# A change to a kernel

A Trainium2 kernel in Tile. Each change is traced through the code before it is run; then its result is given, and at the end why.

## The inputs

From the reference program:

~~~python
D_MODEL = 1024
BATCH = 1
SEQ = 1024
DEPTH = 2
GRID_W = 64
CTX_LEN = 256
EPS = 1e-6
D_FF = 4 * D_MODEL
N_MOD = 6
NA_HEADS = 8
NA_HEAD_DIM = D_MODEL // 16
NA_WIDTH = NA_HEADS * NA_HEAD_DIM
NA_KH = 8
NA_KW = 16
LRU_WIDTH = D_MODEL // 2
LRU_HEADS = 8
LRU_BLOCK = LRU_WIDTH // LRU_HEADS
LRU_CONV = 4
LRU_C = 8.0
GLA_HEADS = 4
GLA_DK = D_MODEL // 16
GLA_DV = D_MODEL // 8
GLA_KEY = GLA_HEADS * GLA_DK
GLA_VAL = GLA_HEADS * GLA_DV
GLA_RANK = 16
GLA_TAU = 16.0
GLA_CHUNK = 64
GQA_HEADS = 8
GQA_KV_HEADS = 2
GQA_HEAD_DIM = D_MODEL // 16
GQA_Q = GQA_HEADS * GQA_HEAD_DIM
GQA_KV = GQA_KV_HEADS * GQA_HEAD_DIM
Q_BLOCK = 128
ROPE_THETA = 10000.0
EVEN_IN = 3 * NA_WIDTH + 2 * LRU_WIDTH
EVEN_SPLITS = (NA_WIDTH, 2 * NA_WIDTH, 3 * NA_WIDTH, 3 * NA_WIDTH + LRU_WIDTH)
ODD_IN = 2 * GLA_KEY + 2 * GLA_VAL + 2 * GLA_RANK + GQA_Q + 2 * GQA_KV
kernel_name = 'hybrid_natten_rglru_gla_gqa_prefix'
F32 = jnp.float32
~~~

The reference program's inputs, by name, type and shape:

~~~text
x: float32 [1, 1024, 1024]
c: float32 [1, 1024]
ctx: float32 [1, 256, 1024]
c_ctx: float32 [1024]
norm1_w: float32 [2, 1024]
norm2_w: float32 [2, 1024]
w_mod: float32 [2, 1024, 6144]
b_mod: float32 [2, 6144]
w_ff1: float32 [2, 1024, 4096]
w_ff2: float32 [2, 4096, 1024]
w_in_even: float32 [1, 1024, 2560]
na_rpb: float32 [1, 8, 15, 31]
lru_conv_w: float32 [1, 4, 512]
lru_conv_b: float32 [1, 512]
lru_wa: float32 [1, 2, 8, 64, 64]
lru_ba: float32 [1, 2, 512]
lru_wx: float32 [1, 2, 8, 64, 64]
lru_bx: float32 [1, 2, 512]
lru_lambda: float32 [1, 2, 512]
w_out_even: float32 [1, 1024, 1024]
w_in_odd: float32 [1, 1024, 2336]
gla_wa2: float32 [1, 2, 16, 256]
gla_ba: float32 [1, 2, 256]
gla_norm_w: float32 [1, 128]
gqa_q_norm_w: float32 [1, 64]
gqa_k_norm_w: float32 [1, 64]
w_out_odd: float32 [1, 1024, 1024]
final_norm_w: float32 [1024]
~~~

## The kernel

This version passes the check below. Parts that the changes do not touch are left out, as marked.

~~~python
from contextlib import ExitStack
from itertools import chain
import numpy as np
import concourse.bass as bass
import concourse.tile as tile
from concourse import mybir
from concourse._compat import with_exitstack
F32 = mybir.dt.float32
F32R = mybir.dt.float32r
I32 = mybir.dt.int32
AF = mybir.ActivationFunctionType
OP = mybir.AluOpType
PSUM = bass.MemoryType.PSUM
DRAM = bass.MemoryType.DRAM
D = 1024
NL = 1024
NC = 256
KT = 8
EPS = 1e-6
NEG = -1e30
CH = [(0, 512), (512, 512), (1024, 256)]
R_N1, R_N2, R_FN, R_CW, R_CB, R_BA, R_BX, R_LAM, R_GB, R_QN, R_KN, R_END = (
    0, 16, 32, 40, 56, 60, 68, 76, 84, 88, 89, 90)
class Emit:
    def __init__(self, ctx, tc, A, out, dbg):
# ... lines 26 to 28 left out
        self.cp = e(tc.tile_pool(name="const", bufs=1))
        self.sp = e(tc.tile_pool(name="slots", bufs=45))
        self.fp = e(tc.tile_pool(name="stage", bufs=2))
        self.tp = e(tc.tile_pool(name="temps", bufs=6))
        self.yp = e(tc.tile_pool(name="tiny", bufs=12))
        self.pp = e(tc.tile_pool(name="psum", bufs=8, space=PSUM))
        self.dp = e(tc.tile_pool(name="scratch", bufs=1, space=DRAM))
# ... lines 36 to 40 left out
    def mark(self, s):
        if 'mark' in self.dbg:
            self.dbg['mark'](s)
    def nm(self, s):
        self.n += 1
        return f"{s}{self.n}"
    def S(self, shape, dt=F32, name="s"):
        return self.sp.tile(shape, dt, name=self.nm(name), tag="s", padded_shape=None)
    def T(self, shape, dt=F32, name="t"):
        return self.tp.tile(shape, dt, name=self.nm(name), tag="t")
    def Y(self, shape, name="y"):
        return self.yp.tile(shape, F32, name=self.nm(name), tag="y")
    def C(self, shape, dt=F32, name="c"):
        return self.cp.tile(shape, dt, name=self.nm(name))
    def P(self, shape=(128, 512)):
        return self.pp.tile(list(shape), F32, name=self.nm("ps"), tag="ps")
    def w_plan(self, items):
        self.wplan += items
    def w_dma(self, i):
        key, ap, shape = self.wplan[i]
        st = self.fp.tile([128] + list(shape), F32, name=self.nm("wst"), tag="ws")
        self.nc.sync.dma_start(st, ap)
        self.wstate[i] = (st, shape)
# ... lines 64 to 70 left out
            def later():
                yield
                self.nc.vector.tensor_tensor(lo, st, hi.bitcast(F32), op=OP.subtract)
# ... lines 74 to 77 left out
    def w_ahead(self, n_split, n_dma):
        end = len(self.wplan)
        while self.wsp < min(end, self.wpos + n_split):
            self.w_load(self.wsp + 1)
            self.w_split(self.wsp)
            self.wsp += 1
        self.w_load(min(self.wsp + n_dma, self.wpos + n_split + n_dma))
    def w_load(self, upto):
        while self.wd < min(len(self.wplan), upto):
            self.w_dma(self.wd)
            self.wd += 1
    def w_take(self, key, n_split=1, n_dma=2):
        assert self.wplan[self.wpos][0] == key, (key, self.wplan[self.wpos][0])
        i = self.wpos
        self.w_ahead(1, 0)
        self.wpos += 1
        self.w_ahead(n_split, n_dma)
        return self.wstate.pop(i)
    def mm3(self, ps, w, u, start, stop):
        t = self.nc.tensor
        t.matmul(ps, w[0], u[0], start=start, stop=False)
        t.matmul(ps, w[0], u[1], start=False, stop=False)
        t.matmul(ps, w[1], u[0], start=False, stop=stop)
    def split(self, hi, lo, src, scale=None):
        if scale is None:
            self.nc.scalar.copy(hi, src)
            self.nc.vector.tensor_tensor(lo, src, hi.bitcast(F32), op=OP.subtract)
        else:
            self.nc.scalar.activation(hi, src, AF.Copy, scale=scale)
            self.nc.vector.scalar_tensor_tensor(lo, src, scale, hi.bitcast(F32),
                                                op0=OP.mult, op1=OP.subtract)
class Act:
    def __init__(self, E, nk, ctx=True):
        self.E, self.t, self.nk = E, {}, nk
    def tile(self, k, c):
        key = (k, c) if c < 2 else (k // 2, 2)
        if key not in self.t:
            shape = [128, 2, 512] if c < 2 else [128, 2, 2, 256]
            self.t[key] = self.E.S(shape, F32R, name="act")
        return self.t[key]
    def part(self, k, c, i):
        t = self.tile(k, c)
        return t[:, i, :] if c < 2 else t[:, k % 2, i, :]
    def both(self, k, c, lo=0, n=None):
        n = n or CH[c][1]
        return self.part(k, c, 0)[:, lo:lo + n], self.part(k, c, 1)[:, lo:lo + n]
class Res:
    def __init__(self, E, nk, ctx=True):
        self.lat = [E.S([128, 1024], name="hl") for _ in range(nk)]
        self.ctx = [E.S([128, 4, 256], name="hc") for _ in range((nk + 3) // 4)] if ctx else None
    def part(self, k, c):
        return self.lat[k][:, c * 512:c * 512 + 512] if c < 2 else self.ctx[k // 4][:, k % 4, :]
def setup(E):
    nc, A = E.nc, E.A
    E.ident = E.C([128, 128], name="ident")
# ... lines 133 to 136 left out
    E.cs = E.C([128, 8, 32], name="cs")
    nc.gpsimd.memset(E.cs, 0.0)
    E.eps = E.C([128, 1], name="eps")
    nc.vector.memset(E.eps, EPS)
    E.one = E.C([128, 1], name="one")
    nc.vector.memset(E.one, 1.0)
    E.mhalf = E.C([128, 1], name="mhalf")
# ... lines 144 to 146 left out
    E.ones = E.C([128, 128], F32R, name="ones")
# ... lines 148 to 152 left out
    E.mod = [E.C([128, 6, 8, 2], name=f"mod{l}") for l in range(2)]
    E.gain = {}
# ... lines 155 to 157 left out
    def put(r, n, ap):
        nc.sync.dma_start(rows[r:r + n, :], ap)
# ... lines 160 to 173 left out
    E.par = E.C([128, R_END], name="par")
    E.bm = E.C([128, 96], name="bm")
    return rows, brow
def params_turn(E, rows, brow):
    nc = E.nc
    ps = E.P()
    nc.tensor.transpose(ps[:, :R_END], rows, E.ident[:R_END, :R_END])
    nc.tensor.transpose(ps[:, 128:224], brow, E.ident[:96, :96])
    nc.vector.tensor_copy(E.par, ps[:, :R_END])
    nc.vector.tensor_copy(E.bm, ps[:, 128:224])
class Mods:
    def __init__(self, E, passes, ahead):
        self.E, self.plan, self.ahead = E, [p + (k,) for p in passes for k in range(KT)], ahead
        self.got, self.n = [], 0
# ... lines 188 to 201 left out
        E, nc = self.E, self.E.nc
# ... lines 203 to 241 left out
def make_gain(E, l, which, a, b):
    r, j = ((R_N1, 1), (R_N2, 4))[which]
    if (l, which) not in E.gain:
        E.gain[l, which] = E.C([128, 8, 2], name="gain")
    g = E.gain[l, which]
    for v in range(2):
        E.nc.vector.scalar_tensor_tensor(g[:, a:b, v], E.mod[l][:, j, a:b, v], 1.0,
                                         E.par[:, r + 8 * l + a:r + 8 * l + b], op0=OP.add, op1=OP.mult)
def mod_part(E, src, r, u, k, c, gain, shift, pool=False):
    nc = E.nc
    v = 0 if c < 2 else 1
    f = E.T([128, CH[c][1]])
    hi, lo = u.part(k, c, 0), u.part(k, c, 1)
    nc.vector.scalar_tensor_tensor(f, src, gain[:, k, v:v + 1], r, op0=OP.mult, op1=OP.mult)
    nc.scalar.activation(hi, f, AF.Identity, bias=shift[:, k, v:v + 1])
    if pool:
        nc.scalar.activation(f, f, AF.Identity, bias=shift[:, k, v:v + 1])
    yield
    yield
    if pool:
        nc.gpsimd.tensor_tensor(lo, f, hi.bitcast(F32), op=OP.subtract)
    else:
        nc.vector.scalar_tensor_tensor(lo, f, shift[:, k, v:v + 1], hi.bitcast(F32), op0=OP.add, op1=OP.subtract)
    yield
def start(E):
    nc = E.nc
    E.h_d = E.dp.tile([8, 128, 1280], F32, name="h_d")
# ... lines 269 to 318 left out
    for i in range(2):
        nc.sync.dma_start(E.h_d[i * 4:i * 4 + 4, :, 1024:1280].rearrange("k p t -> p k t"), raw.ctx[i])
def proj_fm(E, w, u, cs, done):
    for c in cs:
        n = CH[c][1]
        ps = E.P()
        for k in range(KT):
            E.mm3(ps[:, :n], (w[0][:, k, :], w[1][:, k, :]), u.both(k, c), k == 0, k == KT - 1)
            if k % 2 and k < KT - 1:
                yield
        g = done(c, n, ps)
        if g is not None:
            E.bg.append(g)
        yield
def col_units(key, ap, c0, n):
    return [((key, i), ap[:, c0 + i * 128:c0 + i * 128 + 128].rearrange("(k p) o -> p k o", p=128), [8, 128])
            for i in range(n)]
def run(g):
    while True:
        try:
            next(g)
        except StopIteration as e:
            return e.value
def tick(E):
    now, E.bg = E.bg, []
    now = [g for g in now if next(g, "end") != "end"]
    E.bg = now + E.bg
def store(E, dst, src, lag=4):
    def g():
        for _ in range(lag):
            yield
        E.nc.sync.dma_start(dst, src)
    E.bg.append(g())
def flush(E):
    while E.bg:
        tick(E)
def pipe(gens, gap):
    live, n, todo = [], 0, list(gens)
    while live or todo:
        if todo and n % gap == 0:
            live.append(todo.pop(0))
        live = [g for g in live if next(g, "end") != "end"]
        n += 1
        yield
def drain(g):
    for _ in g:
        pass
# ... lines 366 to 383 left out
    E.n8 = E.C([128, 8], name="n8")
    E.p4 = E.C([128, 8], name="p4")
    nc.vector.tensor_scalar(E.n8, s, -8.0, None, op0=OP.mult)
    nc.vector.tensor_scalar(E.p4, s, 4.0, None, op0=OP.mult)
    E.gw = []
# ... lines 389 to 399 left out
def lru_tile(E, j, xl, gl, ct, o_d):
# ... lines 401 to 416 left out
    R, I, A, CD = ([E.S(sh, name="lru") for _ in range(2)] for sh in ([128, 1024],) * 3 + ([128, 4, 256],))
# ... lines 418 to 468 left out
def na_bias_setup(E):
    nc = E.nc
    d = E.dp.tile([128, 135], F32, name="rpb_d")
# ... lines 472 to 477 left out
    E.rpb_d = d
    E.m1 = E.C([128, 64], name="m1")
    nc.sync.dma_start(E.m1, E.A["k_na_mask"])
    E.m2 = E.S([128, 640], name="m2")
# ... lines 482 to 512 left out
def na_head_mask(E, hd, i):
    nc, raw, b2 = E.nc, hd["b1"], hd["b2"]
    if i < 2:
        m2 = E.m2.rearrange("p (e c) -> p e c", c=64)[:, 5 * i:5 * i + 5]
        nc.gpsimd.tensor_tensor(b2[:, 5 * i:5 * i + 5], raw[:, 3 + 5 * i:8 + 5 * i], m2, op=OP.add)
    else:
        r = raw[:, 8 * i - 16:8 * i - 8]
        nc.gpsimd.tensor_tensor(r, r, E.m1[:, None, :].to_broadcast([128, 8, 64]), op=OP.add)
NA_T0 = [0, 0, 0, 1, 2, 3, 4, 4]
NA_NT = [4, 4, 5, 5, 5, 5, 4, 4]
NA_E0 = [7, 5, 0, 0, 0, 0, 3, 1]
class AttnUnit:
    def __init__(self, E, qs, pieces, vtiles, soft, groups, o_ps, fin=None):
        self.E, self.qs, self.pieces, self.vtiles, self.soft = E, qs, pieces, vtiles, soft
        self.groups, self.o_ps, self.fin = groups, o_ps, fin
        self.nt = len(vtiles)
        self.nb = (self.nt + 3) // 4
    def scores(self):
        E, nc = self.E, self.E.nc
# ... lines 532 to 544 left out
    def exp(self):
        for i, s in enumerate(self.ss):
            self.E.nc.scalar.activation(s, s, AF.Exp, bias=self.nm, accum_out=self.st[:, 5 + i:6 + i])
    def norm(self):
        nc, st = self.E.nc, self.st
        if len(self.ss) > 1:
            nc.vector.tensor_tensor(st[:, 5:6], st[:, 5:6], st[:, 6:7], op=OP.add)
        nc.vector.reciprocal(st[:, 7:8], st[:, 5:6])
        for s, n in zip(self.ss, self.groups):
            nc.gpsimd.tensor_tensor(s, s, st[:, 7:8].to_broadcast([128, n]), op=OP.mult)
        self.cols = [s[:, o:o + 128] for s, n in zip(self.ss, self.groups) for o in range(0, n, 128)]
        self.pts = []
    def turn(self, b):
        E, nc = self.E, self.E.nc
        m = min(4, self.nt - 4 * b)
        ps = E.P()
        for t in range(m):
            nc.tensor.transpose(ps[:, t * 128:t * 128 + 128], self.cols[4 * b + t], E.ident)
        pt = E.S([128, m, 2, 128], F32R, name="pt")
        src = ps[:, :m * 128].rearrange("p (t q) -> p t q", q=128)
        nc.scalar.copy(pt[:, :, 0], src)
        nc.vector.tensor_tensor(pt[:, :, 1], src, pt.bitcast(F32)[:, :, 0], op=OP.subtract)
        self.pts.append(pt)
    def values(self):
        o_ps = self.o_ps()
        for t in range(self.nt):
            self.E.nc.tensor.matmul(o_ps, self.vtiles[t], self.pts[t // 4][:, t % 4].rearrange("p a q -> p (a q)"),
                                    start=t == 0, stop=t == self.nt - 1, skip_group_check=True)
def run_attention(E, units, fill=None, lag=3):
    live = [None] * (lag + 3)
    later = []
    units = iter(units)
    while True:
# ... lines 578 to 583 left out
        if a:
            a.norm()
        if u:
            u.nm = u.nm()
        if later:
            later.pop(0)()
        if live[-1] and live[-1].fin:
            later += [lambda: None, live[-1].fin()]
        if b:
# ... lines 593 to 598 left out
        tick(E)
        if fill is not None:
            next(fill, None)
def attn_out(E, ps, parity, dst, flip=False):
    nc = E.nc
    a = slice(64 * parity, 64 * parity + 64)
# ... lines 605 to 617 left out
    def __init__(self, E):
        self.E, self.ps = E, None
    def part(self, i):
        def f():
            if self.ps is None:
                self.ps = self.E.P()
            return self.ps[:, i * 256:i * 256 + 256]
        return f
# ... lines 626 to 634 left out
    def soft(pss, ss, st):
        (pa, pb), (s,) = pss, ss
        nc.vector.tensor_tensor_reduce(out=s[:, :na], in0=pa[:, :na], in1=bias[:, :na], scale=1.0, scalar=NEG,
                                       op0=OP.add, op1=OP.max, accum_out=st[:, 0:1])
        nc.vector.tensor_scalar(s[:, na + 256:], pb[:, 256:512], 1.0, None, op0=OP.mult, op1=OP.max,
                                accum_out=st[:, 2:3])
        nc.vector.tensor_tensor_reduce(out=s[:, na:na + 256], in0=pb[:, :256], in1=bias[:, na:], scale=1.0,
                                       scalar=st[:, 0:1], op0=OP.add, op1=OP.max, accum_out=st[:, 1:2])
        def neg():
            nc.vector.tensor_scalar(st[:, 3:4], st[:, 1:2], st[:, 2:3], -1.0, op0=OP.max, op1=OP.mult)
            return st[:, 3:4]
        return neg
    vt = [hd["v"][:, t] for t in range(t0, t0 + nt)] + [hd["x"][:, 3, i * 128:i * 128 + 128] for i in range(2)]
    return AttnUnit(E, q, keys, vt, soft, [na + 512], o_ps, fin)
def na_ctx_unit(E, m, hd, o_ps, fin):
    nc = E.nc
    q = tuple(hd["x"][:, i, m * 128:m * 128 + 128] for i in range(2))
    def soft(pss, ss, st):
        nc.vector.tensor_scalar(ss[0], pss[0][:, :256], 1.0, None, op0=OP.mult, op1=OP.max, accum_out=st[:, 2:3])
        def neg():
            nc.vector.tensor_scalar(st[:, 3:4], st[:, 2:3], -1.0, None, op0=OP.mult)
            return st[:, 3:4]
        return neg
    vt = [hd["x"][:, 3, i * 128:i * 128 + 128] for i in range(2)]
    return AttnUnit(E, q, [[hd["x"][:, 2]]], vt, soft, [256], o_ps, fin)
def na_attention(E, qk_d, v_d, O, head, fill=None):
    heads = {0: head}
    for i in range(4):
        na_head_mask(E, heads[0], i)
    ol = {}
    def head_units(h):
# ... lines 666 to 669 left out
        def fin(pair, m):
            def f():
                rows = slice(par * 64, par * 64 + 64)
                if m < 8:
                    attn_out(E, pair.ps, par, ol[j][0][rows, (m - 1) * 128:(m + 1) * 128], True)
                else:
                    attn_out(E, pair.ps, par, ol[j][1][rows, :])
                return lambda: rest(m)
            return f
        def rest(m):
            if par == 1 and m in (3, 7, 9):
                c = (3, 7, 9).index(m)
                src = ol[j][0][:, c * 512:c * 512 + 512] if c < 2 else ol[j][1]
                E.split(O.part(j, c, 0), O.part(j, c, 1), src)
        for m in range(8):
            if m == 2 and h + 1 < 8:
                heads[h + 1] = na_head_load(E, h + 1, qk_d, v_d)
            if m >= 4 and h + 1 < 8:
                na_head_mask(E, heads[h + 1], m - 4)
            if m % 2 == 0:
# ... lines 690 to 692 left out
        for m in range(2):
            yield na_ctx_unit(E, m, hd, pair.part(m), fin(pair, 9) if m else None)
    run_attention(E, (g for h in range(8) for g in head_units(h)), fill)
def mixer0_plan(E):
    wi = E.A["w_in_even"][0]
    for nm, c0, j in M0_ORDER:
        if nm == "v":
            for i in range(2):
                E.w_plan([((nm, j, i), wi[i * 512:(i + 1) * 512, c0:c0 + 256].rearrange("(k p) o -> p k o", p=128),
                           [4, 256])])
        else:
            E.w_plan([((nm, j), wi[:, c0:c0 + 128].rearrange("(k p) o -> p k o", p=128), [8, 128])])
    out_plan(E, E.A["w_out_even"][0], 4, 0, (0, 2, 1))
# ... lines 706 to 708 left out
MODS_FROM = 1
def mixer0(E, u, st):
    nc = E.nc
    o_d = [E.dp.tile([4, 128, 2, n], F32, name=E.nm("o_d")) for _, n in CH]
    qk_d = [[E.dp.tile([2, 128, 1280], F32, name=E.nm("qk_d")) for _ in range(4)] for _ in range(2)]
    v_d = E.dp.tile([2, 10, 128, 512], F32, name="v_d")
    xg = {}
    E.lrus = []
    def step_lru(n=1):
        for _ in range(n):
            while E.lrus and next(E.lrus[0], "end") == "end":
                E.lrus.pop(0)
    def sink(nm, j):
# ... lines 722 to 725 left out
        def done(c, n, ps):
            if nm in "xg":
                i = "xg".index(nm)
                dst = xg[j][i][:, c * 512:c * 512 + 512] if c < 2 else xg[j][2][:, i]
                if nm == "x":
# ... lines 731 to 733 left out
            else:
                t = E.S([128, 2, n], F32R, name="qks")
                hi, lo, src = t[:, 0], t[:, 1], ps[:, :n]
                if nm == "q" and c < 2:
                    hi, lo = (a.rearrange("p (r q) -> p r q", q=64)[:, :, ::-1] for a in (hi, lo))
                    src = src.rearrange("p (r q) -> p r q", q=64)
                E.split(hi, lo, src, 0.125 if nm == "q" else None)
                store(E, qk_d["qk".index(nm)][j][:, :, CH[c][0]:CH[c][0] + n].rearrange("i p t -> p i t"),
                      t.bitcast(F32))
        return done
    first = [E.w_take(M0_ORDER[i][::2], 1 - i, 2) for i in range(2)]
    acc = {}
    for half in range(2):
        for c in range(3):
            n = CH[c][1]
            for k in range(4 * half, 4 * half + 4):
                for i in range(2):
                    if k == 0:
                        acc[i, c] = E.P()
                    E.mm3(acc[i, c][:, :n], (first[i][0][:, k], first[i][1][:, k]), u.both(k, c), k == 0, k == KT - 1)
        next(st, None)
    for i, (nm, _, j) in enumerate(M0_ORDER[:2]):
        done = sink(nm, j)
        for c in range(3):
            done(c, CH[c][1], acc.pop((i, c)))
    del first
    next(st, None)
    lru_setup(E)
# ... lines 762 to 779 left out
    for nm, c0, j in M0_ORDER[2:]:
        for i, _ in enumerate(values(j) if nm == "v" else proj_fm(E, E.w_take((nm, j), 2, 2), u, range(3), sink(nm, j))):
            tick(E)
            step_lru(i % 2)
            if nm in "qk" and j >= MODS_FROM:
                step(mods)
        if nm == "g":
            E.lrus.append(lru_tile(E, j, *xg.pop(j), o_d))
# ... lines 788 to 795 left out
    O = Act(E, 4)
    def load(t, c):
        for k in range(4) if c < 2 else (0, 2):
            nc.sync.dma_start(t.tile(k, c).bitcast(F32),
                              o_d[c][k] if c < 2 else o_d[c][k:k + 2].rearrange("k p i t -> p k i t"))
    res = []
    def rest():
        drain(mods)
        yield from out_early(E, 0, (0, 2, 1), load)
        for _ in range(9):
            yield
        flush(E)
        yield from load_res(E, res)
    fill = rest()
    na_attention(E, qk_d, v_d, O, head, fill)
    drain(fill)
    return O, res[0]
def load_res(E, res, ctx=True):
    h = Res(E, 8, ctx)
    res.append(h)
    nc = E.nc
    for k in range(8):
        nc.sync.dma_start(h.lat[k], E.h_d[k, :, 0:1024])
        yield
    if ctx:
        for i in range(2):
            nc.sync.dma_start(h.ctx[i], E.h_d[i * 4:i * 4 + 4, :, 1024:1280].rearrange("k p t -> p k t"))
            yield
def twice(g):
    while next(g, "end") != "end":
        next(g, None)
        yield
def step(g, n=1):
    for _ in range(n):
        if g is not None:
            next(g, None)
def out_plan(E, w, early, late, cs):
    for k0, keys in ((early, [("we", c) for c in cs]), (late, ["wo"])):
        rows = w[k0 * 128:(k0 + 4) * 128].rearrange("(k p) o -> p k o", p=128)
        for key in keys:
            E.w_plan([((key, i), rows[:, :, i * 256:i * 256 + 256], [4, 256]) for i in range(4)])
def out_early(E, l, cs, load):
    nc = E.nc
    gate = E.mod[l][:, 2]
    def put(ps, both, n, c):
        m = CH[c][1]
        nc.scalar.activation(both[:, 1], ps[:, :m], AF.Copy, scale=gate[:, n, int(c == 2):int(c == 2) + 1])
        yield
        yield
        nc.gpsimd.tensor_tensor(both[:, 0], both[:, 0], both[:, 1], op=OP.add)
        for _ in range(4):
            yield
        nc.sync.dma_start(E.h_d[n, :, CH[c][0]:CH[c][0] + m], both[:, 0])
    todo = [(c, n) for c in cs for n in range(8)]
    got = []
    def fetch(i):
        while len(got) < min(i, len(todo)):
            c, n = todo[len(got)]
            t0, m = CH[c]
            got.append(E.S([128, 2, m], name="he"))
            nc.sync.dma_start(got[-1][:, 0], E.h_d[n, :, t0:t0 + m])
    E.w_ahead(1, 1)
    for i, (c, n) in enumerate(todo):
        m = CH[c][1]
        if n == 0:
            O = Act(E, 4)
            load(O, c)
            yield
            yield
            yield
        if n % 2 == 0:
            w = E.w_take((("we", c), n // 2), 1, 1)
        fetch(i + 2)
        ps = E.P()
        o = n % 2 * 128
        for k in range(4):
            E.mm3(ps[:, :m], (w[0][:, k, o:o + 128], w[1][:, k, o:o + 128]), O.both(k, c), k == 0, k == 3)
            if k == 1 or k == 2 and c < 2:
                yield
        E.bg.append(put(ps, got[i], n, c))
        got[i] = None
        yield
def out_proj(E, l, O, h, c, W, fill, norm):
    nc = E.nc
    gate = E.mod[l][:, 2]
    v = 0 if c < 2 else 1
    m = CH[c][1]
    for n in range(8):
        if n // 2 not in W:
            W[n // 2] = E.w_take(("wo", n // 2), 1, 2)
        w, o = W[n // 2], n % 2 * 128
        ps = E.P()
        for k in range(4):
            E.mm3(ps[:, :m], (w[0][:, k, o:o + 128], w[1][:, k, o:o + 128]), O.both(k, c), k == 0, k == 3)
            if k == 1:
                step(fill, 2)
        if n:
            step(norm)
        nc.vector.scalar_tensor_tensor(h.part(n, c), ps[:, :m], gate[:, n, v:v + 1], h.part(n, c),
                                       op0=OP.mult, op1=OP.add)
        step(fill, 2)
def rms_bcast(E, tiles, n, ones, inv, lag=3):
    nc = E.nc
    acc = None
    for t in tiles:
        q = E.T([128, n])
        nc.scalar.activation(q, t, AF.Square)
        if acc is None:
            acc = q
        else:
            nc.vector.tensor_tensor(acc, acc, q, op=OP.add)
        yield
    sq = E.S([128, 2, n], F32R, name="sq")
    E.split(sq[:, 0], sq[:, 1], acc)
    for _ in range(lag):
        yield
    ps = E.P()
    for i in range(2):
        nc.tensor.matmul(ps[:, :n], ones, sq[:, i], start=i == 0, stop=i == 1)
    yield
    r = E.T([128, n])
    nc.scalar.activation(r, ps[:, :n], AF.Sqrt, bias=E.eps, scale=inv)
    nc.vector.reciprocal(r, r)
    yield
    return r
def norm_mod(E, h, u, c, gain, shift):
    nc = E.nc
    n = CH[c][1]
    acc = None
    for k in range(KT):
        q = E.T([128, n])
        nc.scalar.activation(q, h.part(k, c), AF.Square)
        if acc is None:
            acc = q
        else:
            nc.vector.tensor_tensor(acc, acc, q, op=OP.add)
        yield
    for _ in range(2):
        yield
    ps = E.P()
    m = n // 128
    for i in range(m):
        nc.tensor.matmul(ps[:, i:i + 1], acc[:, i * 128:i * 128 + 128], E.one, start=True, stop=True)
    st = E.Y([128, 8], name="nst")
    nc.vector.tensor_scalar(st[:, 0:m], ps[:, 0:m], 1.0 / D, EPS, op0=OP.mult, op1=OP.add)
    nc.gpsimd.tensor_tensor(st[:, 4:4 + m], st[:, 0:m], E.mhalf.to_broadcast([128, m]), op=OP.pow)
    for _ in range(3):
        yield
    r = E.P()
    for i in range(m):
        nc.tensor.transpose(r[:, i * 128:i * 128 + 128], st[:, 4 + i:5 + i].to_broadcast([128, 128]), E.ident)
    yield
    yield from pipe([mod_part(E, h.part(k, c), r[:, :n], u, k, c, gain, shift) for k in range(KT)], 1)
def ff_ops(cs, G=2, lead=False):
    ops = []
    n = 32 // G
    for g in range(n):
        for c in cs:
            ops.append((1, g, c))
            prev = (g, cs[cs.index(c) - 1]) if c != cs[0] else (g - 1, cs[-1])
            if prev[0] >= 0:
                ops.append((2,) + prev)
    ops.append((2, n - 1, cs[-1]))
    if lead:
        a, b = cs
        ops = [(1, 0, a), (1, 1, a), (2, 0, a), (1, 0, b), (2, 1, a), (1, 1, b), (2, 0, b),
               (1, 2, a), (2, 1, b)] + [o for o in ops if o[1] > 1 and o != (1, 2, a)]
    if len(cs) == 3:
        a, b, c = cs
        g, h = n - 2, n - 1
        ops = [o for o in ops if o[1] < g and o != (2, g - 1, c)] + [
            (1, g, a), (2, g - 1, c), (1, g, b), (2, g, a), (1, h, a), (2, g, b), (1, h, b), (2, h, a),
            (1, g, c), (1, h, c), (2, h, b), (2, g, c), (2, h, c)]
    return ops
def ff_plan(E, l, ops, G=2):
    w1, w2 = E.A["w_ff1"][l], E.A["w_ff2"][l]
    seen = set()
    for kind, g, _ in ops:
        if (kind, g) in seen:
            continue
        seen.add((kind, g))
        for i in range(g * G, g * G + G):
            if kind == 1:
                ap, shape = w1[:, i * 128:(i + 1) * 128].rearrange("(k p) o -> p k o", p=128), [8, 128]
            else:
                ap, shape = w2[i * 128:(i + 1) * 128, :], [1024]
            E.w_plan([((f"w{kind}", l, i), ap, shape)])
def ff(E, l, u, h, ops, G=2, fill=None, after=None, slow=None):
    nc = E.nc
    gate = E.mod[l][:, 5]
    hid, W = {}, {}
    fills = [fill] if fill is not None else []
    left = {}
    for o in ops:
        left[o[2]] = left.get(o[2], 0) + (o[0] == 2)
    pace = 3
    def tick(n):
        for _ in range(n):
            while fills and next(fills[0], "end") == "end":
                fills.pop(0)
    def ff1(g, c):
        n = CH[c][1]
        for i in range(G):
            w = W[1, g][i]
            ps = E.P()
            for k in range(KT):
                E.mm3(ps[:, :n], (w[0][:, k], w[1][:, k]), u.both(k, c), k == 0, k == KT - 1)
            r = E.T([128, n])
            nc.scalar.activation(r, ps[:, :n], AF.Relu)
            nc.gpsimd.tensor_tensor(r, r, r, op=OP.mult)
            t = (E.S if c < 2 else E.T)([128, 2, n], F32R, name="hid")
            E.split(t[:, 0], t[:, 1], r)
            hid[g, c, i] = t
            tick(2 * pace + 1 if c < 2 else pace)
            if c < 2:
                step(slow)
    def ff2(g, c):
        n = CH[c][1]
# ... lines 1014 to 1024 left out
        for i in range(G):
            del hid[g, c, i]
    last = {o[:2]: i for i, o in enumerate(ops)}
    def need(i):
        if i < len(ops) and ops[i][:2] not in W:
            kind, g, _ = ops[i]
            E.w_ahead(G, 0)
            W[kind, g] = [E.w_take((f"w{kind}", l, g * G + j), 0, 0) for j in range(G)]
            E.w_load(E.wpos + 2)
    need(0)
    for i, (kind, g, c) in enumerate(ops):
        need(i + 1)
        if i + 4 > len(ops):
            E.w_ahead(i + 4 - len(ops), 2)
        (ff1, ff2)[kind - 1](g, c)
        if last[kind, g] == i:
            del W[kind, g]
        left[c] -= kind == 2
        if kind == 2 and left[c] == 0 and after is not None:
            fills.append(after(c))
            pace = 1
    return fills
O_GQ, O_GK, O_GV, O_GG, O_LR, O_Q, O_K, O_V = 0, 256, 512, 1024, 1536, 1568, 2080, 2208
def gqa_setup(E):
    nc = E.nc
    b = E.T([128, 128])
    nc.vector.memset(b, 0.0)
    for h in range(2):
        nc.vector.memset(b[h * 64:h * 64 + 64, h * 64:h * 64 + 64], 1.0)
    E.blk = E.C([128, 128], F32R, name="blk")
    nc.vector.tensor_copy(E.blk, b)
# ... lines 1056 to 1076 left out
    def soft(pss, ss, st):
        for i in range(3):
            n = 512 if i < 2 else 256
            dst = ss[0][:, i * 512:i * 512 + 512] if i < 2 else ss[1]
            nc.vector.tensor_scalar(dst, pss[i][:, :n], 1.0, None, op0=OP.mult, op1=OP.max,
                                    accum_out=st[:, i:i + 1])
        nc.vector.tensor_tensor(st[:, 3:4], st[:, 0:1], st[:, 1:2], op=OP.max)
        def neg():
            nc.vector.tensor_scalar(st[:, 4:5], st[:, 3:4], st[:, 2:3], -1.0, op0=OP.max, op1=OP.mult)
            return st[:, 4:5]
        return neg
    vt = [vl[:, t] for t in range(8)] + [vc[:, t] for t in range(2)]
    return AttnUnit(E, qs, pieces, vt, soft, [1024, 256], o_ps, fin)
def gqa_load(E, q_d, h):
    j, o = h // 2, (h % 2) * 64
    q = []
    for i in range(2):
        t = E.S([128, 1024], F32R, name="qst")
        for z in range(2):
            E.nc.sync.dma_start(t.bitcast(F32)[z * 64:z * 64 + 64], q_d[j][i, o:o + 64, :])
        q.append(t)
    return q
def gqa_attention(E, q_d, q0, kl, kc, vl, vc, O, fill=None):
    heads = {0: q0}
    ol = {}
    def units():
        for h in range(8):
# ... lines 1104 to 1107 left out
            for m in range(8):
                if m == 2 and h + 1 < 8:
                    heads[h + 1] = gqa_load(E, q_d, h + 1)
                if m % 2 == 0:
# ... lines 1112 to 1114 left out
    def fin(pair, m, j, par):
        def f():
            attn_out(E, pair.ps, par, ol[j][par * 64:par * 64 + 64, (m - 1) * 128:(m + 1) * 128])
            return lambda: rest(m, j, par)
        return f
    def rest(m, j, par):
        if par == 1 and m % 4 == 3:
            c = m // 4
            E.split(O.part(j, c, 0), O.part(j, c, 1), ol[j][:, c * 512:c * 512 + 512])
    run_attention(E, units(), fill)
def gla_dir(E, d, j, R):
    nc = E.nc
# ... lines 1127 to 1132 left out
    for c in range(3):
        n = CH[c][1]
        ps = E.P()
        nc.tensor.matmul(ps[:, :n], R["wa2"][:, d, j * 128:j * 128 + 128], part(R["lr"], R["lrc"], c),
                         start=True, stop=True)
        nc.scalar.activation(part(el, ec, c), ps[:, :n], AF.Abs, bias=b)
        nc.vector.tensor_scalar(part(gl, gc, c), ps[:, :n], b, 0.0, op0=OP.add, op1=OP.min)
# ... lines 1140 to 1183 left out
    def batch(chs):
        m = len(chs)
        ps = E.P()
        for i, ch in enumerate(chs):
# ... lines 1188 to 1194 left out
        for i, ch in enumerate(chs):
            for h in range(2):
                nc.tensor.matmul(pu[64 * h:64 * h + 64, i * 128:i * 128 + 128],
                                 kt[:, i * 128 + 64 * h:i * 128 + 64 * h + 64],
                                 v[ch][:, (2 * j + h) * 128:(2 * j + h) * 128 + 128], start=True, stop=True)
        yield
        t = E.T([128, 512])
# ... lines 1202 to 1204 left out
        for i, ch in enumerate(chs):
            n = order.index(ch) + 1
            new = t[:, i * 128:i * 128 + 128]
            if n == 10:
# ... lines 1209 to 1219 left out
def gla_out(E, c, head, R):
# ... lines 1221 to 1224 left out
    for d in range(2):
        ps = E.P()
        for i in range(4):
            ch = c * 4 + i
            nc.tensor.matmul(ps[:, i * 128:i * 128 + 128], R["kin", d][:, ch * 128:ch * 128 + 128],
                             R["qz", d][h][:, ch * 128:ch * 128 + 128], start=True, stop=True)
        pss.append(ps)
    yield
# ... lines 1233 to 1242 left out
    for i in range(4):
        ch = c * 4 + i
        for d in range(2):
            nc.tensor.matmul(po[:, i], R["qz", d][h][:, ch * 128:ch * 128 + 128], R["ss", d][:, ch],
                             start=d == 0, stop=False)
        for d in range(2):
            nc.tensor.matmul(po[:, i], att[:, d, i], v[ch][:, head * 128:head * 128 + 128], start=False, stop=d == 1)
    yield
    st = E.Y([128, 8], name="gst")
# ... lines 1252 to 1271 left out
def mixer1_plan(E):
    wi = E.A["w_in_odd"][0]
    def unit(key, c0, n=128):
        E.w_plan([(key, wi[:, c0:c0 + n].rearrange("(k p) o -> p k o", p=128), [8, n])])
    def values(nm, j):
        for i in range(2):
            c0 = (O_GV if nm == "gv" else O_GG) + j * 256
            E.w_plan([((nm, j, i), wi[i * 512:i * 512 + 512, c0:c0 + 256].rearrange("(k p) o -> p k o", p=128),
                       [4, 256])])
    at = {"k": O_K, "v": O_V, "q": O_Q, "gk": O_GK, "gq": O_GQ}
    for nm, j in M1_ORDER:
        if nm in ("gv", "gg"):
            values(nm, j)
        elif nm != "lr":
            unit((nm, j), at[nm] + j * 128)
    out_plan(E, E.A["w_out_odd"][0], 0, 4, (0, 1))
def mixer1(E, u, norms):
# ... lines 1289 to 1293 left out
    q_d = [E.dp.tile([2, 128, 1024], F32, name=E.nm("q_d")) for _ in range(4)]
    k_d = E.dp.tile([2, 128, 1280], F32, name="k_d")
    sg_d = E.dp.tile([2, 8, 128, 256], F32, name="sg_d")
    o_d = E.dp.tile([2, 4, 128, 2, 512], F32, name="go_d")
    wq, wk = E.par[:, R_QN:R_QN + 1], E.par[:, R_KN:R_KN + 1]
    def spill(dst, c, n, scale=None):
        def put(f):
            t = E.S([128, 2, n], F32R, name="qkst")
            E.split(t[:, 0], t[:, 1], f, scale)
            store(E, dst[:, :, CH[c][0]:CH[c][0] + n].rearrange("i p t -> p i t"), t.bitcast(F32))
        return put
    def k_done(c, n, ps):
        return head_norm(E, ps, n, wk, c, cosin if c < 2 else None, spill(k_d, c, n))
    v_d = E.dp.tile([2, 128, 10, 128], F32, name="gv_d")
# ... lines 1308 to 1322 left out
    def q_done(j):
        return lambda c, n, ps: head_norm(E, ps, n, wq, c, cosin, spill(q_d[j], c, n, 0.125))
    def drive(main, side=None, per=1):
        for _ in main:
            tick(E)
            step(side, per)
    def token_major(w, t, done):
        c, o = (t // 4, (t % 4) * 128) if t < 8 else (2, (t - 8) * 128)
        ps = E.P()
        for k in range(KT):
            E.mm3(ps[:, :256], u.both(k, c, o, 128), (w[k // 4][0][:, k % 4], w[k // 4][1][:, k % 4]),
                  k == 0, k == KT - 1)
            if k == 3:
                yield
        done(t, ps[:, :256])
        yield
    def gates(w, j, c):
        def done(t, ps):
            g = E.T([128, 2, 128])
            nc.scalar.activation(g, ps.rearrange("p (h v) -> p h v", v=128), AF.Silu)
            nc.gpsimd.tensor_tensor(g, g, R["gn"][:, None, :].to_broadcast([128, 2, 128]), op=OP.mult)
            store(E, sg_d[j, t], g.rearrange("p h v -> p (h v)"))
        for t in range(4 * c, 4 * c + 4):
            yield from token_major(w, t, done)
    def ev(dst, cdst=None):
        def f(c, n, ps):
            nc.scalar.copy(dst[:, c * 512:c * 512 + 512] if c < 2 else cdst, ps[:, :n])
        return f
    def norm_steps():
        while norms:
            if next(norms[0], "end") == "end":
                norms.pop(0)
            yield
    R = {"sg_d": sg_d, "o_d": o_d, "kg": {}, "qg": {}, "kgc": {}, "v": {}}
# ... lines 1357 to 1373 left out
    R["qg"][0] = E.S([128, 1024], name="qg")
    first = []
    for i, key in enumerate(M1_ORDER[:M1_FIRST]):
        if key[0] == "gg":
            first.append([E.w_take(key + (z,), 1, 0) for z in range(2)])
        else:
            first.append(E.w_take(key, 1 if i + 1 < M1_FIRST else 0, 0))
    E.w_load(E.wpos + 2)
    side = norm_steps()
    for c in (0, 2, 1):
        drive(proj_fm(E, first[0], u, [c], v_done), side, 2)
        if c < 2:
            drive(gates(first[1], 0, c), side, 2)
            drive(proj_fm(E, first[2], u, [c], ev(R["qg"][0])), side, 2)
        while len(norms) > (0, 0, 1)[c]:
            step(side)
    del first
    def low_rank():
        for c in range(3):
            n = CH[c][1]
            ps = E.P()
            for k in range(KT):
                g = k % 4
                for i in range(2):
                    nc.tensor.matmul(ps[32 * g:32 * g + 32, :n], wlr[:, k], u.part(k, c, i).bitcast(F32),
                                     start=k < 4 and i == 0, stop=k >= 4 and i == 1)
            nc.scalar.copy(R["lr"][:, c * 512:c * 512 + 512] if c < 2 else R["lrc"], ps[:, :n])
            yield
    def values(j):
        if j == 0:
            vt.extend(E.S([128, 2, 512], name="vtok") for _ in range(5))
            R["v"].update({t: vt[t // 2][:, t % 2] for t in range(10)})
        wv = [E.w_take(("gv", j, i)) for i in range(2)]
        def done(t, ps):
            nc.scalar.copy(R["v"][t][:, j * 256:j * 256 + 256], ps)
        for t in (8, 9, 0, 1, 2, 3, 4, 5, 6, 7):
            yield from token_major(wv, t, done)
    cut = M1_ORDER.index(("gv", 1))
    def unit(nm, j):
        if nm == "gv":
# ... lines 1414 to 1416 left out
        if nm == "gg":
            w = [E.w_take((nm, j, i), 1, 2) for i in range(2)]
            return chain(gates(w, j, 0), gates(w, j, 1))
        w = E.w_take((nm, j), 2 if (nm, j) in M1_ORDER[:cut] else 1)
        if nm == "gk":
# ... lines 1422 to 1433 left out
    def gla():
        for j in range(2):
            while j and not ready:
                yield
            yield from pipe([gla_dir(E, d, j, R) for d in range(2)], 2)
            if j == 0:
                R["att"] = E.S([128, 2, 4, 128], name="att")
                nc.gpsimd.memset(R["att"], 0.0)
            yield from pipe([gla_out(E, c, 2 * j + h, R) for h in range(2) for c in range(2)], 3)
# ... lines 1443 to 1448 left out
    O = Act(E, 4)
# ... lines 1450 to 1452 left out
        kl.append(E.S([128, 1024], F32R, name="kl"))
        vl.append(E.S([128, 8, 128], F32R, name="vl"))
# ... lines 1455 to 1461 left out
    for _ in range(8):
        step(side)
        step(mods)
        tick(E)
    res = []
    def load(t, c):
        for k in range(4):
            nc.sync.dma_start(t.tile(k, c).bitcast(F32), o_d[c, k])
    def rest():
        for _ in twice(side):
            step(mods)
            yield
        for _ in range(5):
            step(mods)
            yield
        drain(mods)
        yield from out_early(E, 1, (0, 1), load)
        for _ in range(9):
            yield
        flush(E)
        yield from load_res(E, res, False)
    fill = rest()
    gqa_attention(E, q_d, q0, kl, [kc[:, g] for g in range(2)], vl,
                  [kc[:, 2 + g].rearrange("p (t v) -> p t v", t=2) for g in range(2)], O, fill)
    drain(fill)
    return O, res[0]
def final(E, h, c, fw):
# ... lines 1489 to 1494 left out
            ps = E.P()
            for k in range(4):
                nc.tensor.transpose(ps[:, k * 128:k * 128 + 128],
                                    h.lat[b * 4 + k][:, t0:t0 + 128], E.ident)
            q = E.T([128, 512])
            nc.scalar.activation(q, ps, AF.Square, accum_out=st[:, b:b + 1])
            pss.append(ps)
            yield
        nc.vector.tensor_tensor(st[:, 2:3], st[:, 0:1], st[:, 1:2], op=OP.add)
        nc.scalar.activation(st[:, 3:4], st[:, 2:3], AF.Sqrt, bias=E.eps, scale=1.0 / D)
        nc.vector.reciprocal(st[:, 4:5], st[:, 3:4])
        o = E.S([128, 1024], name="o")
        for b in range(2):
            nc.vector.scalar_tensor_tensor(o[:, b * 512:b * 512 + 512], pss[b], st[:, 4:5],
                                           fw[:, b * 512:b * 512 + 512], op0=OP.mult, op1=OP.mult)
        nc.sync.dma_start(E.out[0, t0:t0 + 128], o)
        yield
@with_exitstack
def kernel_body(ctx: ExitStack, tc: tile.TileContext, A, out, dbg=None, upto=99):
    E = Emit(ctx, tc, A, out, dbg)
    nc = E.nc
    def dump(h, ctxp=True):
        for k in range(8):
            nc.sync.dma_start(dbg["dbg"][k, :, 0:1024], h.lat[k])
        if ctxp:
            for i in range(2):
                nc.sync.dma_start(dbg["dbg"][i * 4:i * 4 + 4, :, 1024:1280].rearrange("k p t -> p k t"), h.ctx[i])
    E.mark('setup')
    setup(E)
    st = start(E)
    u = next(st)
    E.mark('mixer0')
    O, h0 = mixer0(E, u, st)
    del u
    if upto == 1:
        for k in range(8):
            for c in range(3):
                t = E.T([128, CH[c][1]])
                nc.vector.tensor_tensor(t, O.part(k, c, 0).bitcast(F32), O.part(k, c, 1).bitcast(F32), op=OP.add)
                nc.sync.dma_start(dbg["dbg"][k, :, CH[c][0]:CH[c][0] + CH[c][1]], t)
        return
    E.mark('out0')
    ops0 = ff_ops([0, 2, 1])
    ff_plan(E, 0, ops0)
    mixer1_plan(E)
    u = Act(E, 8)
    norm = [norm_mod(E, h0, u, c, E.gain[0, 1], E.mod[0][:, 3]) for c in range(3)]
    W = {}
    out_proj(E, 0, O, h0, 0, W, None, norm[0])
    out_proj(E, 0, O, h0, 2, W, norm[0], norm[2])
    out_proj(E, 0, O, h0, 1, W, chain(norm[0], norm[2]), norm[1])
    drain(chain(norm[0], norm[2]))
    del O, W
    if upto == 2:
        return dump(h0)
    E.mark('ff0')
    u1 = Act(E, 8)
    def norm1(c):
        yield from norm_mod(E, h0, u1, c, E.gain[1, 0], E.mod[1][:, 0])
        for k in range(8 if c < 2 else 0):
            nc.sync.dma_start(E.h_d[k, :, c * 512:c * 512 + 512], h0.part(k, c))
    mods = Mods(E, [("b", 0, 5), ("b", 1, 0), ("b", 1, 1)], 1).run()
    for _ in range(7):
        next(mods)
    fills = ff(E, 0, u, h0, ops0, fill=norm[1], after=norm1, slow=mods)
    drain(mods)
    del u
    if upto == 3:
        return dump(h0)
    E.mark('mixer1')
    O, h = mixer1(E, u1, fills)
    if upto == 5:
        for k in range(8):
            for c in range(2):
                t = E.T([128, CH[c][1]])
                nc.vector.tensor_tensor(t, O.part(k, c, 0).bitcast(F32), O.part(k, c, 1).bitcast(F32), op=OP.add)
                nc.sync.dma_start(dbg["dbg"][k, :, CH[c][0]:CH[c][0] + CH[c][1]], t)
        return
    E.mark('out1')
    ops1 = ff_ops([0, 1], lead=True)
    ff_plan(E, 1, ops1)
    u = Act(E, 8)
    norm = [norm_mod(E, h, u, c, E.gain[1, 1], E.mod[1][:, 3]) for c in range(2)]
    W = {}
    out_proj(E, 1, O, h, 0, W, None, norm[0])
    out_proj(E, 1, O, h, 1, W, norm[0], norm[1])
    drain(norm[0])
    del O, W
    if upto == 6:
        return dump(h, False)
    E.mark('ff1')
    fw = E.S([128, 1024], name="fw")
    nc.sync.dma_start(fw, E.A["final_norm_w"].rearrange("(o f) -> o f", o=1).to_broadcast([128, 1024]))
    fills = ff(E, 1, u, h, ops1, fill=norm[1], after=lambda c: final(E, h, c, fw))
    E.mark('final')
    for f in fills:
        drain(f)
def na_masks():
    qc = np.arange(64)
    st = np.clip(qc - 8, 0, 48)
    c = np.arange(64)
    ok = (c[None] >= st[:, None]) & (c[None] < st[:, None] + 16)
    m = np.where(ok, 0.0, NEG).astype(np.float32)
    m1 = np.concatenate([m[::-1], m[::-1]], 0)
    m2 = np.repeat(m1[:, None, :], 10, 1)
    m2[:64, 8:] = NEG
    m2[64:, 0] = NEG
    m2[64:, 9] = NEG
    return np.ascontiguousarray(m1), np.ascontiguousarray(m2.reshape(128, 640))
def constants():
    m1, m2 = na_masks()
    p = np.arange(128)
    pos = np.where((p % 64 < 32)[:, None], (np.arange(1024) // 64)[None], (np.arange(1024) % 64)[None]).astype(np.float32)
    inv = np.float32(10000.0) ** (-(np.arange(16, dtype=np.float32)) / np.float32(16))
    ang = (pos * inv[p % 16][:, None]).astype(np.float32)
    sin = np.sin(ang) * np.where(p % 32 < 16, -1.0, 1.0).astype(np.float32)[:, None]
    rope = np.stack([np.cos(ang), sin], 1).astype(np.float32)
    tri = np.stack([p[:, None] <= p[None], p[:, None] >= p[None]], 1).astype(np.float32)
    return {"k_rope": rope, "k_tri": tri, "k_ident": np.eye(128, dtype=np.float32), "k_na_mask": m1, "k_na_mask2": m2}
_INS = ["x", "c", "ctx", "c_ctx", "norm1_w", "norm2_w", "w_mod", "b_mod", "w_ff1", "w_ff2", "w_in_even", "na_rpb",
        "lru_conv_w", "lru_conv_b", "lru_wa", "lru_ba", "lru_wx", "lru_bx", "lru_lambda", "w_out_even", "w_in_odd",
        "gla_wa2", "gla_ba", "gla_norm_w", "gqa_q_norm_w", "gqa_k_norm_w", "w_out_odd", "final_norm_w"]
def kernel(**inputs):
    import concourse.bacc as bacc
    from concourse.bass_utils import run_bass_kernel_spmd
    nc = bacc.Bacc("TRN2", target_bir_lowering=False, num_devices=1)
    arrays, A = {}, {}
    for name, a in [(n, inputs[n]) for n in _INS] + list(constants().items()):
        a = np.ascontiguousarray(a)
        arrays[f"in_{name}"] = a
        A[name] = nc.dram_tensor(f"in_{name}", a.shape, mybir.dt.from_np(a.dtype), kind="ExternalInput").ap()
    out = nc.dram_tensor("out_0", (1, NL, D), F32, kind="ExternalOutput").ap()
# ... lines 1627 to 1631 left out
~~~

## The check

Each version is built for the chip and then run in the instruction-level simulator with its race detector on. The run must end, and the outputs must be finite and agree with the reference within bounds. A version can fail by a data race, a semaphore race, a deadlock, NaN or inf, wrong values, a read of memory that it has not written, or a refusal by the build. The simulator fills memory that was never written with NaN and refuses most reads of bytes that still belong to an earlier tile. Tile gives a tile its slot at its first write; tiles of one tag take their slots in the order in which the code first writes them, while other ready work may be reordered; a deadlock over slots is found when the kernel is built.

## Change 1, to the kernel above

~~~diff
--- before.py
+++ after.py
@@ -888,12 +888,13 @@
         for k in range(4):
             E.mm3(ps[:, :m], (w[0][:, k, o:o + 128], w[1][:, k, o:o + 128]), O.both(k, c), k == 0, k == 3)
             if k == 1:
-                step(fill, 2)
+                step(fill)
         if n:
             step(norm)
         nc.vector.scalar_tensor_tensor(h.part(n, c), ps[:, :m], gate[:, n, v:v + 1], h.part(n, c),
                                        op0=OP.mult, op1=OP.add)
-        step(fill, 2)
+        step(fill)
+    step(norm)
 def rms_bcast(E, tiles, n, ones, inv, lag=3):
     nc = E.nc
     acc = None
@@ -946,7 +947,7 @@
         nc.tensor.transpose(r[:, i * 128:i * 128 + 128], st[:, 4 + i:5 + i].to_broadcast([128, 128]), E.ident)
     yield
     yield from pipe([mod_part(E, h.part(k, c), r[:, :n], u, k, c, gain, shift) for k in range(KT)], 1)
-def ff_ops(cs, G=2, lead=False):
+def ff_ops(cs, G=2):
     ops = []
     n = 32 // G
     for g in range(n):
@@ -956,17 +957,18 @@
             if prev[0] >= 0:
                 ops.append((2,) + prev)
     ops.append((2, n - 1, cs[-1]))
-    if lead:
+    if len(cs) == 2:
         a, b = cs
-        ops = [(1, 0, a), (1, 1, a), (2, 0, a), (1, 0, b), (2, 1, a), (1, 1, b), (2, 0, b),
-               (1, 2, a), (2, 1, b)] + [o for o in ops if o[1] > 1 and o != (1, 2, a)]
-    if len(cs) == 3:
-        a, b, c = cs
-        g, h = n - 2, n - 1
-        ops = [o for o in ops if o[1] < g and o != (2, g - 1, c)] + [
-            (1, g, a), (2, g - 1, c), (1, g, b), (2, g, a), (1, h, a), (2, g, b), (1, h, b), (2, h, a),
-            (1, g, c), (1, h, c), (2, h, b), (2, g, c), (2, h, c)]
-    return ops
+        return [(1, 0, a), (1, 1, a), (2, 0, a), (1, 0, b), (2, 1, a), (1, 1, b), (2, 0, b),
+                (1, 2, a), (2, 1, b)] + [o for o in ops if o[1] > 1 and o != (1, 2, a)]
+    first = (2, 0, cs[1])
+    ops.remove(first)
+    ops.insert(ops.index((1, 0, cs[2])), first)
+    a, b, c = 0, 2, 1
+    g, h = n - 2, n - 1
+    return [o for o in ops if o[1] < g and o != (2, g - 1, c)] + [
+        (1, g, a), (2, g - 1, c), (1, g, b), (2, g, a), (1, h, a), (2, g, b), (1, h, b), (2, h, a),
+        (1, g, c), (1, h, c), (2, h, b), (2, g, c), (2, h, c)]
 def ff_plan(E, l, ops, G=2):
     w1, w2 = E.A["w_ff1"][l], E.A["w_ff2"][l]
     seen = set()
@@ -1534,16 +1536,16 @@
                 nc.sync.dma_start(dbg["dbg"][k, :, CH[c][0]:CH[c][0] + CH[c][1]], t)
         return
     E.mark('out0')
-    ops0 = ff_ops([0, 2, 1])
+    ops0 = ff_ops([2, 0, 1])
     ff_plan(E, 0, ops0)
     mixer1_plan(E)
     u = Act(E, 8)
     norm = [norm_mod(E, h0, u, c, E.gain[0, 1], E.mod[0][:, 3]) for c in range(3)]
     W = {}
-    out_proj(E, 0, O, h0, 0, W, None, norm[0])
-    out_proj(E, 0, O, h0, 2, W, norm[0], norm[2])
-    out_proj(E, 0, O, h0, 1, W, chain(norm[0], norm[2]), norm[1])
-    drain(chain(norm[0], norm[2]))
+    out_proj(E, 0, O, h0, 2, W, None, norm[2])
+    out_proj(E, 0, O, h0, 0, W, norm[2], norm[0])
+    out_proj(E, 0, O, h0, 1, W, chain(norm[2], norm[0]), norm[1])
+    drain(chain(norm[2], norm[0]))
     del O, W
     if upto == 2:
         return dump(h0)
@@ -1571,7 +1573,7 @@
                 nc.sync.dma_start(dbg["dbg"][k, :, CH[c][0]:CH[c][0] + CH[c][1]], t)
         return
     E.mark('out1')
-    ops1 = ff_ops([0, 1], lead=True)
+    ops1 = ff_ops([0, 1])
     ff_plan(E, 1, ops1)
     u = Act(E, 8)
     norm = [norm_mod(E, h, u, c, E.gain[1, 1], E.mod[1][:, 3]) for c in range(2)]
~~~

### Trace

1. Hunks in order.
 - `out_proj`: each `step(fill, 2)` becomes `step(fill)`, so a pass makes 16 fill steps instead of 32. A new `step(norm)` follows the loop. This touches tags "t" (6 slots), "s" (45 slots), "ps" (8 banks), and u and h.
 - `ff_ops`: the `lead` argument goes. Two columns give the former lead list. Three columns move `(2,0,cs[1])` forward and use a fixed tail with a,b,c = 0,2,1.
 - `kernel_body`: the order of layer 0 becomes 2, 0, 1 in both `ff_ops` and `out_proj`, with the chains exchanged to match.
 - Layer 1 calls `ff_ops([0, 1])`.

2. Does the added `step(norm)` read a part of h too early? The k-th `next` of `norm_mod` squares `h.part(k, c)`. Steps at n=1..7 read k=0..6, each written in the preceding iteration. The added one reads k=7 after `scalar_tensor_tensor(h.part(7, c), ...)` has been issued. The write precedes the read in the code, so Tile records that dependency.

3. Calls of one `norm_mod`:
 - 1..8 are the squares, 9 and 10 are bare yields.
 - 11 issues the column matmuls and `st`; 12 and 13 are bare.
 - 14 makes `r`.
 - 15..25 are the eleven turns of `pipe`. The last `f` and `hi` come at 22 and the last `lo` at 24. Call 26 ends.

4. Layer 0 by hand.
 - Pass c=2: norm[2] reaches call 8.
 - Pass c=0: its 16 fill steps take norm[2] to 24, and norm[0] reaches 8.
 - Pass c=1: the first chain step is norm[2]'s call 25. The second ends norm[2] and makes norm[0]'s call 9. The sixteenth is norm[0]'s call 23. norm[1] reaches 8.
 - `drain(chain(norm[2], norm[0]))` meets an exhausted generator, then finishes norm[0]. Both u columns 2 and 0 are complete before `ff`.

5. The three-column list, n=16, g=14, h=15. The base begins (1,0,2),(1,0,0),(2,0,2),(1,0,1),(2,0,0),(1,1,2),(2,0,1). After the removal and the insertion before (1,0,1) it is (1,0,2),(1,0,0),(2,0,2),(2,0,0),(1,0,1),(1,1,2),(2,0,1). A middle group runs (1,g,2),(2,g-1,1),(1,g,0),(2,g,2),(1,g,1),(2,g,0). The filter keeps groups 0..13 except (2,13,1). The tail supplies (2,13,1) and all twelve operations of groups 14 and 15. None is lost or doubled, and every kind-2 op follows its kind-1 op: (2,15,2) after (1,15,2), (2,14,1) after (1,14,1), (2,15,1) after (1,15,1).

6. Is u column 1 written in the code before (1,0,1) reads it? norm[1] is the fill of `ff` and stands at call 8. (1,0,2) ticks 3 twice, and (1,0,0) ticks 2*3+1=7 twice: 20 ticks, reaching 28, past the 24 needed. Enough even if the left-out part of `ff2` ticks nothing. The former order gave 7+14+6=27. No read of unwritten u.

7. Weight plan. `ff_plan` adds keys at first sight: (1,0),(2,0),(1,1),(2,1)... and in the tail (1,14),(2,14),(1,15),(2,15). `need` takes in the same ops order, so the key assertion in `w_take` holds. `last` is computed over the whole list, so no `W` entry is deleted before its final use.

8. Slots of tag "s". u is 16+4=20, h0 is 8+2=10. A weight unit is counted as hi and lo at 4 KiB each, two slots; the deciding lines of `w_split` are left out. At (1,0,1), `need(5)` takes (1,1) while (1,0) and (2,0) stay: 12 slots, 42 in all. hid[0,0] was consumed by the moved (2,0,0). Then two hid tiles come: 44 if no weight were returned, but (1,0)'s unit 0 has its last reader before the first hid, which makes room.
 The tail at (2,14,0) holds 20+10+12+2=44, and the passing version has the same tail. The `Mods` tiles are left out; if they take two slots beside (1,0,1), the bare count is 46. This needs closing.

9. Which release rule holds? The same tail, at (1,15,2), takes (2,15): 16 weight slots + 30 = 46 if dead u tiles stayed held. That exceeds 45, yet the given version builds with this tail. Under the counts of step 8, a tile is therefore released by its last accessor, not by its Python reference. At (1,0,1) the true peak is 42 at the takes: each i then returns two before adding one. With two `Mods` tiles it is 44. The middle group peaks at 8 weights + 4 hid + 30 = 42, the former figure. In `out_proj` pass c=1 the upper count is O 10, h 10, W 8, one split ahead 2, u 12: 42, also as before.

10. Tag "t", six slots. For c=2 hid tiles are temps. At (1,0,2), i=0: acc of norm[1], r, hid0: 3. acc is last read at call 11, in the first ticks. At (1,0,0) the pipe keeps two `f` alive, since a part's `lo` is issued before the part two later takes its `f`. With two hid and one r that is 5. The norm ends before (2,0,2). In `out_proj`, norm[0]'s pipe with norm[1]'s acc and q makes 4. Temps of `Mods` are left out; one slot remains for them.

11. PSUM: in `out_proj`, the new order holds one product tile, `r` and at times a norm's column tile, under 8. In `ff`, `r` spans calls 14..24, beside one product tile at a time. Distinct live tiles never share a bank, so no `has_written` clearing crosses from one tile to another. The Trainium skill's PSUM page says a `first_mm` clears the bits of the whole bank over the written quadrants; here a product tile keeps its bank to itself until evacuated.

12. Tail and `after`: `left` counts kind-2 ops as before, and c=0 finishes at (2,15,0), c=2 at (2,15,2), c=1 last. The order in which `norm1(c)` is appended to `fills` remains 0, 2, 1, the order of the loop `for c in (0, 2, 1)` in `mixer1`. Column 1 of h0 takes its final value before `norm1(1)` starts.

13. Layer 1: `ff_ops([0, 1])` returns the former list. norm[0] reaches 24 and `drain(norm[0])` ends it. norm[1] starts at 8 and gains 28 ticks in (1,0,0),(1,1,0) before (1,0,1).

14. Weighing: no fault is followed to a failure. The riskiest new access is u column 1 in (1,0,1), closed by `tick(2 * pace + 1 if c < 2 else pace)`, 28 calls against 24. The remaining doubt is slot pressure from the left-out `Mods` lines beside the third weight group, which would show as a deadlock at the build. The forecast is a pass.

Verdict before the run: it passes the check (chance of passing: 85 in 100).

### Result

The version passed the check.

## Why change 1 passed

A near version read memory that it had not written, or went out of bounds:

~~~text
RuntimeError: Attempt to read data for sbuf tensor act1385_7327 (id: 860) accessed memory that's potentially conflicting with
  - pt1294_6876 (line 48, id: 797)
~~~

From that version to this one:

~~~diff
--- before.py
+++ after.py
@@ -895,4 +895,5 @@
                                        op0=OP.mult, op1=OP.add)
         step(fill)
+    step(norm)
 def rms_bcast(E, tiles, n, ones, inv, lag=3):
     nc = E.nc
@@ -1544,6 +1545,6 @@
     out_proj(E, 0, O, h0, 2, W, None, norm[2])
     out_proj(E, 0, O, h0, 0, W, norm[2], norm[0])
-    out_proj(E, 0, O, h0, 1, W, norm[0], norm[1])
-    drain(norm[0])
+    out_proj(E, 0, O, h0, 1, W, chain(norm[2], norm[0]), norm[1])
+    drain(chain(norm[2], norm[0]))
     del O, W
     if upto == 2:
~~~

The weakest place is column 2 of `u`. `norm_mod` issues its last `lo` (k=7) at call 24. Pass c=2 now gives norm[2] eight calls (seven under `if n:`, one from the added `step(norm)`). Pass c=0 adds 16 through the halved `step(fill)`, making 24. `chain(norm[2], norm[0])` then ends the generator in pass c=1, before `ff` reads column 2 in (1,0,2).

The near version lacks both the added `step(norm)` and the chain, which the diff puts in two lines. There norm[2] stands at 7+16=23, and `drain(norm[0])` never resumes it, so `u.part(7, 2, 1)` is never written. Parts 6 and 7 share one tile, which holds its slot through its other writes. The message shows a read of an `act` tile over bytes of a `pt` tile; both use tag "s". The likely pair is the (1,0,2) matmul on that missing `lo` and an attention tile. The message does not name the part.

By count, either the step or the chain alone suffices: 24 calls without the chain, or 23 and then the chain. Neither is run alone. The kernel before the change had `step(fill, 2)`, hence 7+32 calls, enough for the 26 that end a generator, and a chain as well.

The deciding rule, that a generator's writes exist only if it is advanced to them before the reader is emitted, comes from the code. The simulator refuses the stale bytes.

On a chip. No chip run of this version is shown, and a pass in the simulator leaves that open.

The trace in hindsight. The forecast was right. Steps 3 and 4 decided it: last `lo` at call 24, norm[2] at 24 after pass c=0, then finished by the chain. Step 14 ranks column 1 as riskiest, though column 2, where the near version broke, has no call to spare without the chain.

Step 11 is false: "`r` spans calls 14..24". Only the `f` instruction reads `r`, so its last read is at call 22; the bank argument survives. Step 9 undercounts at (1,15,2): the two hid tiles of (1,15,0) are still held for (2,15,0), so 16 weight slots + 30 + 2 = 48, not 46. That exceeds 45 all the more, and its inference stands.

Steps 8 to 10 rested partly on left-out `Mods` and `w_split` lines. The pass settles that doubt: no slot deadlock was built.

To carry over. When a change cuts how often a generator is stepped or reorders which one is drained, count its calls up to its last write and check that it is driven that far before the first reader is emitted.
